# A change to a kernel

A Trainium2 kernel in raw Bass. Each change is traced through the code before it is run; then its result is given, and at the end why.

## The inputs

From the reference program:

~~~python
D_MODEL = 1024
BATCH = 1
SEQ = 2048
DEPTH = 1
N_META = 16
MLA_HEADS = 4
QK_NOPE_DIM = 128
QK_ROPE_DIM = 64
QK_HEAD_DIM = QK_NOPE_DIM + QK_ROPE_DIM
V_HEAD_DIM = 128
Q_LORA_RANK = 256
KV_LORA_RANK = 256
ROPE_THETA = 10000.0
Q_BLOCK = 128
DN_HEADS = 4
DN_HEAD_DIM = 128
DN_WIDTH = DN_HEADS * DN_HEAD_DIM
DN_CONV_WIDTH = 4
DN_CHUNK = 64
MIX_WIDTH = MLA_HEADS * V_HEAD_DIM + DN_WIDTH
IN_COLS = Q_LORA_RANK + KV_LORA_RANK + QK_ROPE_DIM + 3 * DN_WIDTH + DN_WIDTH + 2 * DN_HEADS
D_FF = 2816
FFN_CONV_WIDTH = 3
NORM_EPS = 1e-6
kernel_name = "hymba_mla_gdn_convglu_layer"
_drawn_inputs = setup_inputs
def setup_inputs(seed: int = 0) -> dict:
    key = jax.random.key(seed)
    ks = jax.random.split(key, 26)
    f32 = jnp.float32
    nrm = lambda k, shape, scale: jax.random.normal(k, shape, f32) * scale
    gain = lambda k, shape: 1.0 + 0.02 * jax.random.normal(k, shape, f32)
    Ld = DEPTH
    dt = jnp.exp(jax.random.uniform(ks[14], (Ld, DN_HEADS), f32, math.log(1e-3), math.log(1e-1)))
    return {
        "x": nrm(ks[0], (BATCH, SEQ, D_MODEL), 1.0),
        "meta_tokens": nrm(ks[1], (N_META, D_MODEL), 1.0),
        "attn_norm_w": gain(ks[2], (Ld, D_MODEL)),
        "w_in": nrm(ks[3], (Ld, D_MODEL, IN_COLS), D_MODEL ** -0.5),
        "q_a_norm_w": gain(ks[4], (Ld, Q_LORA_RANK)),
        "w_q_b": nrm(ks[5], (Ld, Q_LORA_RANK, MLA_HEADS * QK_HEAD_DIM), Q_LORA_RANK ** -0.5),
        "kv_a_norm_w": gain(ks[6], (Ld, KV_LORA_RANK)),
        "w_kv_b": nrm(ks[7], (Ld, KV_LORA_RANK, MLA_HEADS * (QK_NOPE_DIM + V_HEAD_DIM)), KV_LORA_RANK ** -0.5),
        "q_norm_w": gain(ks[8], (Ld, QK_HEAD_DIM)),
        "k_norm_w": gain(ks[9], (Ld, QK_HEAD_DIM)),
        "mla_out_norm_w": gain(ks[10], (Ld, V_HEAD_DIM)),
        "dn_conv_w": nrm(ks[11], (Ld, DN_CONV_WIDTH, 3 * DN_WIDTH), DN_CONV_WIDTH ** -0.5),
        "dn_A_log": jnp.log(jax.random.uniform(ks[12], (Ld, DN_HEADS), f32, 1.0, 16.0)),
        "dn_dt_bias": dt + jnp.log(-jnp.expm1(-dt)),
        "dn_out_norm_w": gain(ks[13], (Ld, DN_HEAD_DIM)),
        "w_out": nrm(ks[15], (Ld, MIX_WIDTH, D_MODEL), MIX_WIDTH ** -0.5),
        "ffn_norm_w": gain(ks[16], (Ld, D_MODEL)),
        "w_gate": nrm(ks[17], (Ld, D_MODEL, D_FF), D_MODEL ** -0.5),
        "w_up": nrm(ks[18], (Ld, D_MODEL, D_FF), D_MODEL ** -0.5),
        "ffn_conv_w": nrm(ks[19], (Ld, FFN_CONV_WIDTH, D_FF), FFN_CONV_WIDTH ** -0.5),
        "ffn_conv_b": nrm(ks[20], (Ld, D_FF), 0.01),
        "w_down": nrm(ks[21], (Ld, D_FF, D_MODEL), D_FF ** -0.5),
    }
def setup_inputs(seed=0):
    import zlib
    import numpy as np
    out = dict(_drawn_inputs(seed))
    spreads = {}
    factors = {'q_a_norm_w': 4.972,
     'kv_a_norm_w': 2.909,
     'q_norm_w': 4.541,
     'k_norm_w': 4.69,
     'mla_out_norm_w': 11.256,
     'dn_out_norm_w': 21.721,
     'ffn_norm_w': 4.694,
     'ffn_conv_b': 27.318}
    for name, (base, spread) in spreads.items():
        noise = np.random.default_rng([zlib.crc32(name.encode()), seed]).standard_normal(out[name].shape)
        drawn = base * np.exp(spread * noise) if base else spread * noise
        out[name] = __import__('jax').numpy.asarray(drawn.astype(out[name].dtype))
    for name, factor in factors.items():
        out[name] = (out[name] * factor).astype(out[name].dtype)
    return out
~~~

## The kernel

This version passes the check below. Parts that the changes do not touch are left out, as marked.

~~~python
import collections
from contextlib import ExitStack
import numpy as np
import concourse.bass as bass
from concourse import mybir
F32 = mybir.dt.float32
F32R = mybir.dt.float32r
ALU = mybir.AluOpType
ACT = mybir.ActivationFunctionType
AX = mybir.AxisListType
P = 128
SEQ = 2048
# ... lines 13 to 16 left out
D = 1024
KD = D // P
HEADS = 4
NOPE, ROPE, VD = 128, 64, 128
QK = NOPE + ROPE
HALF = ROPE // 2
LORA = 256
# ... lines 24 to 26 left out
CHUNKS = (DN_PAD + L) // CHUNK
# ... lines 28 to 33 left out
FT = D_FF // P
# ... lines 35 to 61 left out
def steps(eng, n, *parts):
    first, last = min(o for o, _ in parts), max(o for o, _ in parts)
# ... lines 64 to 88 left out
    def sems(self, name, n=2):
        return [self.sem(f"{name}{i}") for i in range(n)]
# ... lines 91 to 100 left out
def stage_project(nc, A, S):
    with ExitStack() as ctx:
# ... lines 103 to 121 left out
        lat_st, first = r.sb("lat_st", [P, 6]), S["q_first"]
# ... lines 123 to 171 left out
        def _(pool):
# ... lines 173 to 192 left out
            for j in range(PAIRS):
                w, to = wd[j % 2], td
# ... lines 195 to 214 left out
        def _(act):
# ... lines 216 to 218 left out
            def front(t):
# ... lines 220 to 226 left out
                act.activation(ss[s][:, 1:2], ss[s][:, 0:1], ACT.Sqrt, bias=eps[:, :],
                               scale=1.0 / D).then_inc(x_root[s], 1)
# ... lines 229 to 330 left out
        def _(pe):
            pe.wait_ge(id_made, 2)
            def turn(t):
# ... lines 334 to 382 left out
def stage_qkv(nc, A, S):
    with ExitStack() as ctx:
# ... lines 385 to 397 left out
        first = S["q_first"]
        def of(t, s):
            return (S["q_lat"][1] if t == 1 else lat[s])[:, :]
        st = [r.sb(f"st{i}", [P, 6]) for i in range(2)]
# ... lines 402 to 434 left out
        turned, qx_ready, kx_ready, stored, v_stored = r.sems("turned"), r.sems("qx_ready"), r.sems("kx_ready"), r.sems("stored"), r.sems("v_stored")
# ... lines 436 to 438 left out
        def _(sp):
# ... lines 440 to 450 left out
            def store(t, s, u):
# ... lines 452 to 454 left out
                for x, to in ((qx, S["qT"]), (kx, S["kT"])):
                    sp.dma_start(to[:, 0:NOPE, cols].rearrange("h d t -> d h t"), x[s][:, 0:4, :]).then_inc(stored[s], 16)
                    for odd in range(2):
                        rows = slice(odd * ROPE, odd * ROPE + ROPE)
                        heads = to.rearrange("(g o) d t -> o g d t", o=2)[odd]
                        sp.dma_start(heads[:, NOPE:QK, cols].rearrange("g d t -> d g t"),
                                     x[s][rows, 4:6, :]).then_inc(stored[s], 16)
# ... lines 462 to 471 left out
            for s in range(2):
                sp.wait_ge(stored[s], 96 * ((TILES + 1 - s) // 2))
# ... lines 474 to 508 left out
        def _(act):
# ... lines 510 to 519 left out
            def latents(t, s, u):
# ... lines 521 to 532 left out
                act.activation(st[s][:, 2:4], st[s][:, 0:2], ACT.Sqrt, bias=eps[:, :],
                               scale=1.0 / LORA).then_inc(lat_root[s], 1)
# ... lines 535 to 562 left out
            def roots(t, s, u):
                act.wait_ge(sums_all[s], u + 1)
                act.activation(hs[s][:, 1, :], hs[s][:, 0, :], ACT.Sqrt, bias=eps[:, :],
                               scale=1.0 / QK).then_inc(roots_made[s], 1)
            def out(t, s, u):
                act.wait_ge(turned[s], u + 1)
                if u:
                    act.wait_ge(stored[s], 96 * u)
# ... lines 571 to 578 left out
        def _(dve):
# ... lines 580 to 583 left out
            def latents(t, s, u):
# ... lines 585 to 587 left out
                dve.reciprocal(st[s][:, 4:6], st[s][:, 2:4]).then_inc(lat_inv[s], 1)
# ... lines 589 to 618 left out
            def scale(t, s, u):
# ... lines 620 to 629 left out
            def out_nope(t, s, u):
                dve.wait_ge(turned[s], u + 1)
                if u:
                    dve.wait_ge(stored[s], 96 * u)
# ... lines 634 to 683 left out
def plain(n, *parts):
    first, last = min(o for o, _ in parts), max(o for o, _ in parts)
    for t in range(-last, n - first):
        for o, part in parts:
            if 0 <= t + o < n:
                part(t + o, (t + o) % 2, (t + o) // 2)
def gates(nc, ctx, A, S, bank, ident, id_made):
    r = Room(nc, ctx, "gt")
    W = NC * 2
# ... lines 693 to 697 left out
    tri, same, only = kqT[:, 0, :], kqT[:, 1, :], [kqT[:, 2 + i, :] for i in range(2)]
    ones = r.sb("ones", [P, 1])
# ... lines 700 to 713 left out
    pA, pB, pC = bank[:, 0:2 * W], bank[:, 2 * W:4 * W], bank[:, 4 * W:4 * W + P]
    pool_step, cleared, masks, loaded = r.sem("pool_step"), r.sem("cleared"), r.sem("masks"), r.sem("loaded")
    chain_v, chain_a = r.sem("chain_v"), r.sem("chain_a")
    sums, turned, stored = r.sem("sums"), r.sem("turned"), r.sem("stored")
    def load(pool):
        assert DN_PAD + N_META == CHUNK
        pool.wait_ge(cleared, 1)
        rows = S["tok"][:, TOKW - 2 * HEADS:TOKW]
        for hh in range(2):
            pool.dma_start(ab[hh * C2:hh * C2 + C2, 1:CHUNKS, :],
                          rows[N_META:L, :].rearrange("(c i) e -> i c e", i=CHUNK)).then_inc(loaded, 16)
            pool.dma_start(ab[hh * C2 + DN_PAD:hh * C2 + C2, 0, :], rows[0:N_META, :]).then_inc(loaded, 16)
        pool.dma_start(bias[:, :], A["dn_dt_bias"][0:1, :].to_broadcast([P, HEADS])).then_inc(loaded, 16)
        pool.dma_start(a_log[:, :], A["dn_A_log"][0:1, :].to_broadcast([P, HEADS])).then_inc(loaded, 16)
    def finished(act):
        act.wait_ge(stored, 16)
    def cleared_made(pool):
        pool.memset(ab[:, :, :], 0.0).then_inc(pool_step, 1)
        pool.wait_ge(pool_step, 1)
        pool.memset(ones[:, :], 1.0).then_inc(cleared, 1)
# ... lines 734 to 752 left out
    def decays(act):
# ... lines 754 to 756 left out
        act.activation(e1[:, :, :], xabs[:, :, :], ACT.Exp, scale=-1.0).then_inc(chain_a, 1)
# ... lines 758 to 766 left out
        for hh in range(2):
            o = act.activation(egl[:, :, :, hh].rearrange("p c g -> p (c g)"), pB[:, hh * W:(hh + 1) * W], ACT.Exp)
        o.then_inc(chain_a, 1)
    def ends(act):
# ... lines 771 to 776 left out
        act.dma_start(S["gcr"], gct).then_inc(stored, 16)
    def vectors(dve):
        n = [0]
        def step(ins, wait=True):
# ... lines 781 to 796 left out
        for hh in range(2):
# ... lines 798 to 801 left out
        for hh in range(2):
            o = dve.memset(g[hh * C2:hh * C2 + 32, 0, :], 0.0)
        step(o)
        for hh in range(2):
# ... lines 806 to 809 left out
        for hh in range(2):
# ... lines 811 to 816 left out
    def products(pe):
# ... lines 818 to 823 left out
        pe.matmul(pB[:, W:2 * W], only[1], gf, start=True, stop=True).then_inc(sums, 1)
    def turn(pe):
# ... lines 826 to 845 left out
        for hh in range(2):
# ... lines 847 to 870 left out
def stage_conv(nc, A, S):
    with ExitStack() as ctx:
# ... lines 873 to 895 left out
        out_act, out_dve, stored, y_stored = r.sem("out_act"), r.sem("out_dve"), r.sem("stored"), [r.sem("y_stored0"), S["cv_y_stored1"]]
# ... lines 897 to 910 left out
        def _(sp):
# ... lines 912 to 922 left out
            def load_delta():
                loaded = S["dn_loaded0"]
                gates_finished(sp)
                sp.wait_ge(stored, 16 * TURNED)
# ... lines 927 to 930 left out
                for hh in range(2):
                    for c in range(2):
                        sp.dma_start(S["dn_kv0"][HALVES[hh], c, :, :], rows[hh, :, c]).then_inc(loaded, 16)
                g_rows = S["gcr"][0:UNITS, :]
                for hh in range(2):
                    sp.dma_start(S["dn_grow0"][HALVES[hh], :, :],
                                 g_rows[:, HALVES[hh]].unsqueeze(0).to_broadcast([C2, UNITS, C2])).then_inc(loaded, 16)
# ... lines 938 to 945 left out
            def store_turned(t, s, u):
                if t < TURNED:
                    sp.wait_ge(out_act, ACT_QUADS * (t + 1))
                    sp.dma_start(S["dtok"][:, t * P:t * P + P].rearrange("(j p) d -> p j d", p=P), ob[:, :, :]).then_inc(stored, 16)
# ... lines 950 to 963 left out
        def _(act):
# ... lines 965 to 989 left out
            def copy(q):
                blocks = QUADS[q][1]
                def run(t, s, u):
                    if t >= TURNED:
                        return
                    if t and q == 0:
                        act.wait_ge(stored, 16 * t)
# ... lines 997 to 1011 left out
        def _(dve):
# ... lines 1013 to 1053 left out
            def out(q):
                blocks = QUADS[q][1]
                def run(t, s, u):
                    if t >= TURNED:
                        return
                    if t and q == 1:
                        dve.wait_ge(stored, 16 * t)
# ... lines 1061 to 1068 left out
        def _(pe):
# ... lines 1070 to 1094 left out
            def turn(q):
                blocks = QUADS[q][1]
                def run(t, s, u):
# ... lines 1098 to 1110 left out
                    for n, j in enumerate(map(int, blocks)):
# ... lines 1112 to 1120 left out
            plain(MT, (0, multiply(0, 0)), (-2, turn(3)), (0, multiply(0, 1)), (-2, turn(4)), (0, multiply(0, 2)),
                  (0, multiply(1, 0)), (-1, turn(0)), (0, multiply(1, 1)), (-1, turn(1)), (0, gates_part(gates_products)),
                  (0, multiply(1, 2)), (0, gates_part(gates_turn)), (-1, turn(2)))
# ... lines 1124 to 1134 left out
DT = -(-CHUNKS // 2)
UNITS = 4
NC = 2 * DT
GLB, NGC, ED, BETA = range(4)
KINDS = 4
C2 = P // 2
HALVES = (slice(0, C2), slice(C2, P))
Q_LOG = -0.5 * float(np.log(P))
def stage_delta(nc, A, S):
    with ExitStack() as ctx:
        r = Room(nc, ctx, "dn")
# ... lines 1146 to 1151 stand in the diff
        kv = [S["dn_kv0"]] + [r.sb(f"kv{i}", [P, 2, 4, P]) for i in range(1, LOADS)]
        grow = [S["dn_grow0"]] + [r.sb(f"grow{i}", [P, UNITS, C2]) for i in range(1, LOADS)]
        gall = [S["dn_gall0"]] + [r.sb(f"gall{i}", [P, UNITS, P]) for i in range(1, LOADS)]
        sqk = r.sb("sqk", [P, UNITS, P])
        sqq = r.sb("sqq", [P, 2, HEADS, C2])
        ss = [r.sb(f"ss{i}", [P, 2 * UNITS]) for i in range(2)]
        lg = [r.sb(f"lg{i}", [P, 2 * UNITS]) for i in range(2)]
        rr = [r.sb(f"rr{i}", [P, 2 * UNITS]) for i in range(2)]
        scs = [r.sb(f"scs{i}", [P, 3, UNITS]) for i in range(2)]
        kscale = [r.sb(f"kscale{i}", [P, UNITS]) for i in range(2)]
        qscale = [r.sb(f"qscale{i}", [P, UNITS]) for i in range(2)]
        offs = [r.sb(f"offs{i}", [P, 2, UNITS, C2]) for i in range(2)]
        dec = r.sb("dec", [P, 2, UNITS, C2])
        egr = r.sb("egr", [P, UNITS, P])
        kbg = [r.sb(f"kbg{i}", [P, UNITS, P]) for i in range(2)]
        vb = [r.sb(f"vb{i}", [P, UNITS, P]) for i in range(2)]
        nn = r.sb("nn", [P, 2, UNITS, C2])
        xx = [r.sb(f"xx{i}", [P, UNITS, 2, C2]) for i in range(2)]
        nt = [r.sb(f"nt{i}", [P, STEPS, UNITS, C2]) for i in range(2)]
        pr = r.sb("pr", [P, UNITS, C2])
        qt = [r.sb(f"qt{i}", [P, UNITS, 2, C2]) for i in range(2)]
        qk = [r.sb(f"qk{i}", [P, UNITS, C2]) for i in range(2)]
        kd = [r.sb(f"kd{i}", [P, UNITS, P]) for i in range(2)]
        wt = [r.sb(f"wt{i}", [P, 2, UNITS, C2]) for i in range(2)]
        uu = [r.sb(f"uu{i}", [P, UNITS, P]) for i in range(2)]
        st = [r.sb(f"st{i}", [P, HEADS, P]) for i in range(2)]
        vn = [r.sb(f"vn{i}", [P, 2, P]) for i in range(2)]
        osb = [r.sb(f"osb{i}", [P, 2, P]) for i in range(2)]
        pK = r.ps("pK", [P, UNITS, 2, C2])
        pB = r.ps("pB", [P, 512])
        pX = [r.ps(f"pX{i}", [P, 512]) for i in range(2)]
        pS = [r.ps(f"pS{i}", [P, 4, P]) for i in range(2)]
        pU = r.ps("pU", [P, UNITS, P])
# ... lines 1185 to 1191 stand in the diff
            r.sems(x) for x in ("small_ready", "kscale_ready", "offs_ready", "dec_strict", "dec_causal", "egr_ready"))
        late_ready, scaled, kk, n_ready, qk_ready = (r.sems(x) for x in ("late_ready", "scaled", "kk", "n_ready", "qk_ready"))
        bt_done, bt_out, x_part, x0_ready, x1_ready, nt_ready = (
# ... lines 1195 to 1202 stand in the diff
            for hh in range(2):
                for c in range(2):
                    queue.dma_start(kv[t % LOADS][HALVES[hh], c, :, :], rows[hh, :, c]).then_inc(loaded[t % LOADS], 16)
        @block.sync
        def _(sp):
            def load(t, s, u):
                if t == 0:
                    return
                if t == 1:
                    sp.wait_ge(S["cv_y_stored1"], 16 * HEADS)
                if t >= LOADS:
                    sp.wait_ge(late_ready[(t - LOADS) % 2], (t - LOADS) // 2 + 1)
# ... lines 1215 to 1219 left out
                for hh in range(2):
                    sp.dma_start(grow[t % LOADS][HALVES[hh], :, :],
                                 g_rows[:, HALVES[hh]].unsqueeze(0).to_broadcast([C2, UNITS, C2])).then_inc(loaded[t % LOADS], 16)
                sp.dma_start(gall[t % LOADS][:, :, :].rearrange("p u n -> p (u n)"),
                             g_rows.rearrange("u n -> (u n)").unsqueeze(0).to_broadcast([P, UNITS * P])).then_inc(loaded[t % LOADS], 16)
            def load_attention(t, s, u):
                if t in (4, 5):
# ... lines 1227 to 1230 left out
                    for half in HALVES:
                        sp.dma_start(f(S["at_qr_lo"][n][half, :]), S["qT"][h, NOPE:QK, cols]).then_inc(S["at_q_loaded"][n], 16)
                if 6 <= t < 6 + AT_GROUPS:
# ... lines 1234 to 1236 left out
                    for half in HALVES:
                        sp.dma_start(S["at_kr_raw"][half, cols], S["kT"][0, NOPE:QK, cols]).then_inc(S["at_loaded"]["kr"][g], 16)
                    sp.dma_start(f(S["at_v"][:, AT_QB * g:AT_QB * g + AT_QB, 1, :]),
                                 S["v"][0, at:at + AT_GW, :].rearrange("(j p) d -> p j d", p=P)).then_inc(S["at_loaded"]["v"][g], 16)
                if t == 6 + AT_GROUPS:
                    for n, name in enumerate(("qT", "kT")):
# ... lines 1243 to 1248 left out
            def store(c):
                def run(t, s, u):
                    sp.wait_ge(o_out[c], t + 1)
                    rows = S["o_dn"][bass.ds(t * P + c * CHUNK, CHUNK), :].rearrange("t (g h d) -> h t g d", h=2, d=P)
                    for hh in range(2):
                        sp.dma_start(rows[hh], osb[c][HALVES[hh], :, :]).then_inc(stored[c], 16)
                return run
            plain(DT, (LOADS, load), (-1, store(0)), (-1, store(1)), (0, load_attention))
            for c in range(2):
                sp.wait_ge(stored[c], 32 * DT)
        @block.gpsimd
        def _(pool):
            pool.memset(st[0][:, :, :], 0.0).then_inc(state_clear, 1)
# ... lines 1262 to 1278 left out
            def late(t, s, u):
                pool.wait_ge(o_out[1], t - 1) if t > 1 else None
# ... lines 1281 to 1285 left out
                pool.tensor_tensor(qt[s][:, :, :, :].rearrange("p (c g) h i -> p c (g h) i", c=2), qT,
                                   egr[:, :, :].rearrange("p (c g) (h i) -> p c (g h) i", c=2, h=2),
                                   ALU.mult).then_inc(late_ready[s], 1)
            def scale(t, s, u):
# ... lines 1290 to 1299 left out
            def start(half, t, s, u, ready):
                pool.tensor_tensor(xx[s][:, :, half, :], nn[:, half, :, :],
                                   level_of[0][:, :].unsqueeze(1).to_broadcast([P, UNITS, C2]), ALU.mult).then_inc(x_part[half], 1)
                pool.wait_ge(x_part[half], t + 1)
                pool.tensor_tensor(xx[s][:, :, half, :], xx[s][:, :, half, :],
                                   ident[:, :].unsqueeze(1).to_broadcast([P, UNITS, C2]), ALU.add).then_inc(ready[s], 1)
# ... lines 1306 to 1318 left out
        def _(act):
            act.preload_act_table_set("natural_log_exp_and_others")
            def square(t, s, u):
# ... lines 1322 to 1324 left out
                act.activation(sqq[:, :, :, :], kqT[t % LOADS][:, HEADS:, :].rearrange("p m (c i) -> p c m i", c=2),
                               ACT.Square).then_inc(squared[s], 1)
            def inverse(t, s, u):
                act.wait_ge(sums[s], u + 1)
                act.wait_ge(late_ready[s], u)
                act.activation(lg[s][:, :], ss[s][:, :], ACT.Ln, bias=eps[:, :]).then_inc(logs[s], 1)
                act.wait_ge(logs[s], u + 1)
                act.activation(rr[s][:, :], lg[s][:, :], ACT.Exp, scale=-0.5).then_inc(roots[s], 1)
            def strict(t, s, u):
# ... lines 1334 to 1338 left out
                for un in range(UNITS):
                    o = act.activation(dec[:, 0, un, :], offs[s][:, 0, un, :], ACT.Exp, bias=scs[s][:, 0, un:un + 1], scale=-1.0)
                o.then_inc(dec_strict[s], 1)
            def causal(t, s, u):
                act.wait_ge(qk_ready[1 - s], u + s)
                for un in range(UNITS):
                    o = act.activation(dec[:, 1, un, :], offs[s][:, 1, un, :], ACT.Exp, bias=scs[s][:, 2, un:un + 1])
                o.then_inc(dec_causal[s], 1)
            def row_decay(t, s, u):
                act.wait_ge(loaded[t % LOADS], 128 * (t // LOADS + 1))
                act.wait_ge(late_ready[1 - s], u + s)
                act.activation(egr[:, :, :], gall[t % LOADS][:, :, :], ACT.Exp, bias=q_log[:, :]).then_inc(egr_ready[s], 1)
            def turned(t, s, u):
# ... lines 1352 to 1354 left out
                act.activation(nn[:, 1, :, :], pB[:, 0:UH].rearrange("p (u n) -> p u n", n=C2), ACT.Copy).then_inc(bt_out[s], 1)
            def level(lv):
                def run(t, s, u):
                    for c in range(2):
                        act.wait_ge(p_done[c], STEPS * t + lv)
                        act.activation(pr[:, 2 * c:2 * c + 2, :], pP[c], ACT.Copy).then_inc(p_out[c], 1)
                return run
            def out(c):
                def run(t, s, u):
                    act.wait_ge(o_done[c], t + 1)
# ... lines 1365 to 1371 stand in the diff
                act.wait_ge(w_done[s], u + 1)
                act.wait_ge(ws[1], t - 1) if t > 1 else None
                for hh in range(2):
                    o = act.activation(wt[s][:, hh, :, :].rearrange("p u n -> p (u n)"),
                                       pS[hh][:, 2:4, :].rearrange("p g n -> p (g n)"), ACT.Copy)
                o.then_inc(w_out[s], 1)
            plain(DT, (0, level(1)), (1, strict), (0, level(2)), (0, level(3)), (-1, out(0)), (0, level(4)), (1, turned),
                  (2, square), (1, causal), (0, level(5)), (1, row_decay), (-1, out(1)), (0, w_part), (2, inverse))
        @block.vector
        def _(dve):
            dve.wait_ge(state_clear, 1)
            def square_sums(t, s, u):
# ... lines 1384 to 1387 left out
                dve.tensor_copy(ss[s][:, UNITS:], pB[:, UH:UH + UNITS]).then_inc(sums[s], 1)
# ... lines 1389 to 1394 left out
            def attention(t, s, u):
                dve.wait_ge(dec_causal[s], u + 1)
                dve.wait_ge(o_done[1], t - 1) if t > 1 else None
                dve.tensor_tensor(qk[s][:, :, :], pK[:, :, 1, :], dec[:, 1, :, :], ALU.mult).then_inc(qk_ready[s], 1)
# ... lines 1399 to 1409 left out
            def u_part(t, s, u):
                dve.wait_ge(u_done[s], 2 * u + 2)
                dve.tensor_copy(uu[s][:, :, :], pU[:, :, :]).then_inc(u_out[s], 1)
            def values(c):
                def run(t, s, u):
                    if c == 0:
                        dve.wait_ge(u_out[s], u + 1)
                    dve.wait_ge(ws[c], t + 1)
                    dve.wait_ge(o_done[c], t)
                    dve.tensor_tensor(vn[c][:, :, :], uu[s][:, 2 * c:2 * c + 2, :], pV, ALU.subtract).then_inc(v_ready[c], 1)
                return run
# ... lines 1421 to 1430 stand in the diff
                            o = dve.scalar_tensor_tensor(
                                out=st[1 - c][:, 2 * gg + hh, :], in0=st[c][:, 2 * gg + hh, :],
                                scalar=egl[:, bass.ds(2 * t + c, 1), gg, hh], in1=pS[hh][:, gg, :],
                                op0=ALU.mult, op1=ALU.add)
                    o.then_inc(s_ready[c], 1)
                return run
            plain(DT, (-1, values(0)), (0, level(1)), (-1, state(0)), (0, level(2)), (1, strict), (0, level(3)),
                  (-1, values(1)), (0, level(4)), (-1, state(1)), (0, level(5)), (2, square_sums), (1, attention), (0, u_part))
        @block.tensor
        def _(pe):
            pe.wait_ge(state_clear, 1)
            def q_norm(t, s, u):
                pe.wait_ge(squared[s], u + 1)
                pe.wait_ge(sums[1 - s], u + s)
                if t >= 1:
# ... lines 1446 to 1453 stand in the diff
                pe.wait_ge(qk_ready[1 - s], u + s)
                for c in range(2):
                    cols = slice(c * CHUNK, c * CHUNK + CHUNK)
                    for gg in range(2):
                        for hh in range(2):
                            m = pe.matmul(pK[HALVES[hh], 2 * c + gg, :, :], kqT[t % LOADS][:, 2 * gg + hh, cols],
                                          kqT[t % LOADS][:, 2 * gg + hh::HEADS, cols], start=True, stop=True)
                m.then_inc(kk[s], 1)
            def turn(t, s, u):
# ... lines 1463 to 1465 left out
                for un in range(UNITS):
                    for rows in HALVES:
                        m = pe.matmul(pB[rows, un * C2:un * C2 + C2], nn[rows, 0, un, :], ident[rows, :], start=True, stop=True)
                m.then_inc(bt_done[s], 1)
            def first(lv):
                def run(t, s, u):
                    if lv == 1:
                        pe.wait_ge(x0_ready[s], u + 1)
                    pe.wait_ge(nt_ready[s], STEPS * u + lv)
                    for c in range(2):
                        pe.wait_ge(x_step[c], STEPS * t + lv - 1)
                        if STEPS * t + lv > 1:
                            pe.wait_ge(p_out[c], STEPS * t + lv - 1)
                        for un in (2 * c, 2 * c + 1):
                            for rows in HALVES:
                                m = pe.matmul(pP[c][rows, un % 2, :], nt[s][rows, lv - 1, un, :], xx[s][rows, un, 0, :],
                                              start=True, stop=True)
                        m.then_inc(p_done[c], 1)
                return run
            def second(lv):
                def run(t, s, u):
                    if lv == 1:
                        pe.wait_ge(x1_ready[s], u + 1)
                    for c in range(2):
                        pe.wait_ge(p_out[c], STEPS * t + lv)
                        for un in (2 * c, 2 * c + 1):
                            if lv < STEPS:
                                for rows in HALVES:
                                    pe.matmul(pQ[c][rows, un % 2, 0, :], xx[s][rows, un, 1, :], pr[rows, un, :], start=True, stop=True)
                            for rows in HALVES:
                                m = pe.matmul(pQ[c][rows, un % 2, 1, :], pr[rows, un, :], xx[s][rows, un, 1, :], start=True, stop=True)
                        m.then_inc(q_done[c], 1)
# ... lines 1498 to 1504 stand in the diff
                        for rows in HALVES:
                            m = pe.matmul(pU[rows, un, :], xx[s][rows, un, 1, :], vb[s][rows, un, :], start=True, stop=True)
# ... lines 1507 to 1514 stand in the diff
                def run(t, s, u):
                    if c == 0:
                        pe.wait_ge(w_out[s], u + 1)
                        pe.wait_ge(s_ready[1], t)
                        pe.wait_ge(v_ready[1], t)
                    else:
                        pe.wait_ge(s_ready[0], t + 1)
                        pe.wait_ge(v_ready[0], t + 1)
                    for gg in range(2):
                        for hh, rows in enumerate(HALVES):
# ... lines 1525 to 1561 stand in the diff
        r = Room(nc, ctx, "at")
        QB, GW, GROUPS, ORDER, key_part = AT_QB, AT_GW, AT_GROUPS, AT_ORDER, at_key_part
        NG = len(ORDER)
        STEPS = [QB * (g + 1) + 1 for _, g in ORDER]
        SCALE = float(QK) ** -0.5
        NPS, NPT, NPX = 3, 3, 3
        WIDEST = [max(N_META + P * (QB * g + i + 1) for _, g in ORDER[x::2] for i in range(QB)) for x in range(2)]
        def cut(i):
            nb = i + 1
# ... lines 1571 to 1598 left out
        TURN = {x: i for i, x in enumerate([(0, 0)] + [x for n in range(NG) for m in range(STEPS[n]) for x in turns(n, m)]
# ... lines 1600 to 1629 left out
        rows = [[r.sb(f"row{i}_{j}", [P, WIDEST[i] - P * (QB - 1 - j)]) for j in range(QB)] for i in range(2)]
# ... lines 1631 to 1645 left out
        pS = [r.ps(f"pS{i}", [P, 512]) for i in range(NPS)]
        pT = [r.ps(f"pT{i}", [P, QB, P]) for i in range(NPT)]
        pO = [r.ps(f"pO{i}", [P, GW]) for i in range(2)]
# ... lines 1649 to 1656 left out
        o_copied, inverted, o_done, m_stored = (r.sem(x) for x in ("o_copied", "inverted", "o_done", "m_stored"))
        stored = [r.sem("stored0"), S["wo_stored"]]
        block = ctx.enter_context(nc.Block())
        @block.sync
        def _(sp):
            def load_q(n):
# ... lines 1663 to 1668 left out
                for half in HALVES:
                    sp.dma_start(f(qr_lo[s][half, :]), S["qT"][h, NOPE:QK, cols]).then_inc(q_loaded[s], 16)
            def load_part(h, what, g):
# ... lines 1672 to 1684 left out
                else:
                    for half in HALVES:
                        sp.dma_start(kr_raw[half, cols], S["kT"][h, NOPE:QK, cols]).then_inc(loaded[what][g], 16)
# ... lines 1688 to 1700 left out
            sp.wait_ge(stored[0], 16 * (LAST_HEAD // 2 + 1))
            sp.dma_start(first_y[:, 0:DNW], S["o_mla"][0:P, :]).then_inc(S["wo_y_loaded"][0], 16)
            for half, of in ((1, S["o_dn"][DN_PAD + P:DN_PAD + 2 * P, :]), (0, S["o_mla"][P:2 * P, :])):
                sp.dma_start(S["wo_y1"][:, half * HEADS:(half + 1) * HEADS, :], of.rearrange("t (h d) -> t h d", d=P)).then_inc(
                    S["wo_y_loaded"][1], 16)
        @block.gpsimd
        def _(pool):
# ... lines 1708 to 1733 left out
            for n, (h, g) in enumerate(ORDER):
                at = N_META + GW * g
                pool.wait_ge(o_done, n + 1)
                pool.dma_start(S["o_mla"][at:at + GW, h * VD:h * VD + VD].rearrange("(i p) d -> p i d", p=P),
                               o_sb[n % 2][:, :, :]).then_inc(stored[n % 2], 16)
# ... lines 1739 to 1747 left out
            pool.wait_ge(stored[0], 16 * NG // 2)
            pool.wait_ge(m_stored, 16)
        @block.scalar
        def _(act):
# ... lines 1752 to 1777 left out
            def exp(n, i):
# ... lines 1779 to 1781 left out
                row, st = rows[n % 2][i], stat[n % 2]
                act.activation(row[:, 0:w], row[:, 0:w], ACT.Exp, bias=st[:, 0, i:i + 1],
                               accum_out=st[:, 1, i:i + 1]).then_inc(p_ready, 1)
# ... lines 1785 to 1791 left out
            def outputs(n):
                act.wait_ge(pv_done, SB[n + 1])
                if n >= 2:
                    act.wait_ge(t_done, TURN[n - 2, None] + 1)
                act.activation(oT[n % 2][:, :], pO[n % 2][:, :], ACT.Copy).then_inc(o_copied, 1)
# ... lines 1797 to 1801 left out
            def first_gate(i):
# ... lines 1803 to 1807 left out
                act.activation(ez[i], first_z[i], ACT.Exp, scale=-1.0).then_inc(step["z_exp"], 1)
# ... lines 1809 to 1811 left out
            def first_roots():
                act.wait_ge(step["eps_set"], 1)
                act.wait_ge(step["summed"], 1)
                act.activation(out_st[:, 1, :], out_st[:, 0, :], ACT.Ln, bias=eps[:, :], scale=1.0 / P).then_inc(step["log"], 1)
                act.wait_ge(step["log"], 1)
                act.activation(out_st[:, 2, :], out_st[:, 1, :], ACT.Exp, scale=-0.5).then_inc(step["rooted"], 1)
# ... lines 1818 to 1841 left out
            act.activation(om[:, :, :], pO[0][0:N_META, :].rearrange("p (h d) -> p h d", h=HEADS), ACT.Copy).then_inc(meta_act, 1)
# ... lines 1843 to 1862 left out
        def _(dve):
# ... lines 1864 to 1916 left out
            def norm(n):
                dve.wait_ge(t_done, TURN[n, None] + 1)
                dve.wait_ge(inverted, n + 1)
                if n >= 2:
                    dve.wait_ge(stored[n % 2], 16 * (n // 2))
                dve.tensor_tensor(o_sb[n % 2][:, :, :], pT[TURN[n, None] % NPT][:, :, :],
                                  stat[n % 2][:, 2, :].unsqueeze(2).to_broadcast([P, QB, VD]), ALU.mult).then_inc(o_done, 1)
# ... lines 1924 to 1996 left out
        def _(pe):
# ... lines 1998 to 2014 left out
            def turn(n, m):
                x = TURN[n, m]
                if x >= NPT:
                    pe.wait_ge(t_used, x - NPT + 1 - outs_until(x - NPT))
                    if outs_until(x - NPT):
                        pe.wait_ge(o_done, outs_until(x - NPT))
# ... lines 2021 to 2087 left out
    rows = [k_lo[:, i * D:(i + 1) * D] for i in range(2)] + [
        v[:, 4 * i:4 * i + 4, :, :].rearrange("p j x d -> p (j x d)") for i in range(4)]
# ... lines 2090 to 2097 left out
def stage_out(nc, A, S):
    with ExitStack() as ctx:
        r = Room(nc, ctx, "ot")
        NH = 2 * HEADS
# ... lines 2102 to 2106 left out
        T_RING = 3
# ... lines 2108 to 2120 left out
        st = [r.sb(f"st{i}", [P, 3, NH]) for i in range(2)]
# ... lines 2122 to 2126 left out
        U_RING = 6
# ... lines 2128 to 2134 left out
        pU = r.ps("pU", [P, KD, P])
# ... lines 2136 to 2144 left out
        xn_ready, xn_turned, u_out = (r.sems(x) for x in ("xn_ready", "xn_turned", "u_out"))
# ... lines 2146 to 2181 left out
        def _(pool):
# ... lines 2183 to 2208 left out
            def store(t, s, n):
                pool.wait_ge(u_out[s], n + 1)
# ... lines 2211 to 2220 left out
        def _(act):
# ... lines 2222 to 2226 left out
            def opened(t, s, u):
# ... lines 2228 to 2230 left out
                act.activation(ez[s][:, :], z[s][:, :], ACT.Exp, scale=-1.0).then_inc(z_exp[s], 1)
# ... lines 2232 to 2236 left out
            def roots(t, s, u):
                act.wait_ge(summed[s], seen(s, u + 1))
                act.activation(st[s][:, 1, :], st[s][:, 0, :], ACT.Ln, bias=eps[:, :], scale=1.0 / P).then_inc(logs[s], 1)
# ... lines 2240 to 2242 left out
                act.activation(st[s][:, 2, :], st[s][:, 1, :], ACT.Exp, scale=-0.5).then_inc(rooted[s], 1)
# ... lines 2244 to 2253 left out
            def u_part(t, s, n):
# ... lines 2255 to 2260 left out
                act.activation(u[t % U_RING][:, :, :], pU[:, :, :], ACT.Copy).then_inc(u_out[s], 1)
            def norm2(t, s, u):
# ... lines 2263 to 2266 left out
                act.activation(st2[s][:, 1:2], st2[s][:, 0:1], ACT.Ln, bias=eps[:, :], scale=1.0 / D).then_inc(h2_log[s], 1)
# ... lines 2268 to 2283 left out
        def _(dve):
# ... lines 2285 to 2303 left out
            def scale(t, s, u):
# ... lines 2305 to 2313 left out
            def join(t, s, n):
# ... lines 2315 to 2317 left out
                x, v, to = u[(t - 4) % U_RING], u[t % U_RING], t_out[c % T_RING]
# ... lines 2319 to 2354 left out
        def _(pe):
            pe.wait_ge(id_made, 2)
            def turn(t, s, u):
# ... lines 2358 to 2393 left out
GS_ORDER = ("S1", "S2", "S3", "S4", "A11", "A12", "A22")
TD_ORDER = (0, 2, 1, 3)
Down = collections.namedtuple("Down", "loads first_a scalar split_a first_b vector tensor second_split second_count")
def down_parts(nc, ctx, A, S, pM, mem, after, U, bank_out):
# ... lines 2398 to 2428 left out
    def out_place(n):
        _, i, p = outs[n]
        row, col = OUT_CORNER[i]
        first = p // 4 * 1024 + row * 512 + p % 4 * P
        return first, slice(col * N, col * N + N)
    def load_b(sp, b, j):
# ... lines 2435 to 2443 left out
        else:
            ft, half = 2 * j + int(name[1]) - 1, int(name[2]) - 1
# ... lines 2446 to 2463 left out
    def scalar(act):
        def load_y(n):
            first, cols = out_place(n)
# ... lines 2467 to 2469 left out
        def store_y(n):
            first, cols = out_place(n)
# ... lines 2472 to 2598 left out
def stage_gate_up(nc, A, S):
    with ExitStack() as ctx:
# ... lines 2601 to 2604 left out
        HALO = TAPS - 1
# ... lines 2606 to 2622 left out
        GW = P // GROUPS
# ... lines 2624 to 2695 left out
        def _(sp):
# ... lines 2697 to 2719 left out
            def store_g(n):
                sb, j = n // PAIRS, n % PAIRS
                sp.wait_ge(g_made, 4 * (n + 1))
                for row, col, name in G_CORNERS:
                    to = S["gs"][GS_ORDER.index(name), :, 4 * sb:4 * sb + 4, j, :]
                    sp.dma_start(to, acc[:, row, col, :].rearrange("p (t n) -> p t n", n=P)).then_inc(g_stored, 16)
            def store_combined(n):
                sb, j = n // PAIRS, n % PAIRS
                sp.wait_ge(g_combined, 4 * (n + 1))
                for c in range(4):
                    to = S["gs"][GS_ORDER.index(f"S{c + 1}"), :, 4 * sb:4 * sb + 4, j, :]
# ... lines 2731 to 2755 left out
        def _(pool):
# ... lines 2757 to 2774 left out
            def products(n):
# ... lines 2776 to 2799 left out
            def store_last(n):
                sb, j = n // PAIRS, n % PAIRS
                pool.wait_ge(g_made, 4 * (n + 1))
                for row, col, name in G_CORNERS:
                    to = S["gs"][GS_ORDER.index(name), :, 4 * sb:4 * sb + 4, j, :]
# ... lines 2805 to 2808 left out
                for c in range(4):
                    to = S["gs"][GS_ORDER.index(f"S{c + 1}"), :, 4 * sb:4 * sb + 4, j, :]
# ... lines 2811 to 2813 left out
        def _(act):
# ... lines 2815 to 2837 left out
            def before(n):
# ... lines 2839 to 2841 left out
                if halo_set(n):
                    act.wait_ge(halo_done, n + 1)
                    first = bank(2 * n + 1, 0)[:, 2 * P:2 * P + 2 * HALO].rearrange("p (r t) -> p r t", t=HALO)
                else:
                    j = n % PAIRS
                    act.wait_ge(halo_kept, j + 1)
                    first = halo[:, 2 * j:2 * j + 2, :]
                act.activation(gb[:, :, 0:HALO], first, ACT.Copy).then_inc(halo_out, 1)
            def convolve(n, row):
# ... lines 2851 to 2863 left out
                act.activation(acc[:, row, :, :].rearrange("p c n -> p (c n)"), gb[:, row, HALO:], ACT.Identity,
                               bias=taps[:, TAPS * FT + ft:TAPS * FT + ft + 1],
                               scale=taps[:, HALO * FT + ft:HALO * FT + ft + 1]).then_inc(conv_begun[row], 1)
# ... lines 2867 to 3175 left out
    S = {name: nc.dram_tensor(f"scr_{name}", shape, F32, kind="Internal").ap() for name, shape in SCRATCH.items()}
# ... lines 3177 to 3186 left out
~~~

## The check

Each version is built for the chip and then run in the instruction-level simulator with its race detector on. The run must end, and the outputs must be finite and agree with the reference within bounds. A version can fail by a data race, a semaphore race, a deadlock, NaN or inf, wrong values, a read of memory that it has not written, or a refusal by the build. The simulator fills memory that was never written with NaN and refuses most reads of bytes that still belong to an earlier tile.

## Change 1, to the kernel above

~~~diff
--- before.py
+++ after.py
@@ -1146,6 +1146,7 @@
         UH = UNITS * C2
         STEPS = LEVELS - 1
         LOADS = 3
+        QUARTERS = ((0, 0), (1, 1), (0, 1), (1, 0))
         level_of, ident, off, eps, q_log, ones = (S[f"dn_{x}"] for x in ("level", "ident", "off", "eps", "q_log", "ones"))
         sc, egl = S["sc"], S["egl"]
         kqT = [S["dn_kqT0"]] + [r.sb(f"kqT{i}", [P, 2 * HEADS, P]) for i in range(1, LOADS)]
@@ -1185,7 +1186,8 @@
         pW = r.ps("pW", [P, 512])
         pP = [p[:, 0:P].rearrange("p (u n) -> p u n", n=C2) for p in pX]
         pQ = [p[:, P:3 * P].rearrange("p (u x n) -> p u x n", u=2, x=2) for p in pX]
-        pO, pV = pU[:, 0:2, :], pW[:, 0:2 * P].rearrange("p (g n) -> p g n", g=2)
+        pV, pO1 = (pW[:, i * 2 * P:(i + 1) * 2 * P].rearrange("p (g n) -> p g n", g=2) for i in range(2))
+        pO = [pU[:, 0:2, :], pO1]
         state_clear, loaded = r.sem("state_clear"), [S["dn_loaded0"]] + r.sems("loaded", LOADS - 1)
         squared, qn_done, sums, logs, roots = (r.sems(x) for x in ("squared", "qn_done", "sums", "logs", "roots"))
         small_ready, kscale_ready, offs_ready, dec_strict, dec_causal, egr_ready = (
@@ -1195,8 +1197,8 @@
             r.sems(x) for x in ("bt_done", "bt_out", "x_part", "x0_ready", "x1_ready", "nt_ready"))
         p_done, p_out, q_done, x_step = (r.sems(x) for x in ("p_done", "p_out", "q_done", "x_step"))
         u_done, w_done, u_out, w_out = (r.sems(x) for x in ("u_done", "w_done", "u_out", "w_out"))
-        ws, v_ready, ks, s_ready, o_done, o_out, stored = (
-            r.sems(x) for x in ("ws", "v_ready", "ks", "s_ready", "o_done", "o_out", "stored"))
+        ws, qs, v_ready, ks, s_ready, o_done, o_out, stored = (
+            r.sems(x) for x in ("ws", "qs", "v_ready", "ks", "s_ready", "o_done", "o_out", "stored"))
         block = ctx.enter_context(nc.Block())
         def load_rows(queue, t):
             rows = S["dtok"][t * P:t * P + P, :].rearrange("(c t) (e h d) -> h t c e d", c=2, h=2, d=P)
@@ -1365,7 +1367,7 @@
                     act.wait_ge(stored[c], 32 * t)
                     for gg in range(2):
                         un = 2 * c + gg
-                        o = act.activation(osb[c][:, gg, :], pO[:, gg, :], ACT.Copy, scale=qscale[s][:, un:un + 1])
+                        o = act.activation(osb[c][:, gg, :], pO[c][:, gg, :], ACT.Copy, scale=qscale[s][:, un:un + 1])
                     o.then_inc(o_out[c], 1)
                 return run
             def w_part(t, s, u):
@@ -1421,10 +1423,7 @@
             def state(c):
                 def run(t, s, u):
                     dve.wait_ge(ks[c], t + 1)
-                    if c == 0:
-                        dve.wait_ge(o_done[1], t)
-                    else:
-                        dve.wait_ge(o_done[0], t + 1)
+                    dve.wait_ge(qs[1 - c], t + c)
                     dve.wait_ge(s_ready[1 - c], t + c)
                     for gg in range(2):
                         for hh in range(2):
@@ -1446,8 +1445,8 @@
                     pe.wait_ge(bt_out[1 - s], u + s)
                 for un in range(UNITS):
                     c, gg = un // 2, un % 2
-                    m = pe.matmul(pB[:, UH + un:UH + un + 1], sqq[:, c, 2 * gg:2 * gg + 2, :].rearrange("p h i -> p (h i)"),
-                                  ones[:, :], start=True, stop=True)
+                    for hh, rows in enumerate(HALVES):
+                        m = pe.matmul(pB[rows, UH + un:UH + un + 1], sqq[:, c, 2 * gg + hh, :], ones[:, :], start=True, stop=True)
                 m.then_inc(qn_done[s], 1)
             def products(t, s, u):
                 pe.wait_ge(loaded[t % LOADS], 128 * (t // LOADS + 1))
@@ -1498,7 +1497,7 @@
                 return run
             def final(t, s, u):
                 pe.wait_ge(scaled[s], u + 1)
-                pe.wait_ge(o_out[1], t)
+                pe.wait_ge(o_out[0], t)
                 for c in range(2):
                     pe.wait_ge(x_step[c], STEPS * (t + 1))
                     for un in (2 * c, 2 * c + 1):
@@ -1507,8 +1506,9 @@
                     m.then_inc(u_done[s], 1)
                 pe.wait_ge(s_ready[1], t)
                 for un in range(UNITS):
-                    for hh, rows in enumerate(HALVES):
-                        m = pe.matmul(pS[hh][:, 2 + un // 2, un % 2 * C2:un % 2 * C2 + C2], kbg[s][rows, un, :],
+                    for hh, half in QUARTERS:
+                        rows, to = HALVES[hh], HALVES[half]
+                        m = pe.matmul(pS[hh][to, 2 + un // 2, un % 2 * C2:un % 2 * C2 + C2], kbg[s][rows, un, to],
                                       xx[s][rows, un, 1, :], start=True, stop=True)
                 m.then_inc(w_done[s], 1)
             def predict(c):
@@ -1525,37 +1525,38 @@
                             m = pe.matmul(pV[rows, gg, :], wt[s][:, hh, 2 * c + gg, :], st[c][:, 2 * gg + hh, :],
                                           start=True, stop=True)
                     m.then_inc(ws[c], 1)
+                    if c == 0:
+                        pe.wait_ge(late_ready[s], u + 1)
+                        pe.wait_ge(u_out[s], u + 1)
+                    pe.wait_ge(o_out[c], t)
+                    for gg in range(2):
+                        for hh, rows in enumerate(HALVES):
+                            m = pe.matmul(pO[c][rows, gg, :], qt[s][:, 2 * c + gg, hh, :], st[c][:, 2 * gg + hh, :], start=(gg == 0),
+                                          stop=False, skip_group_check=True)
+                    m.then_inc(qs[c], 1)
                 return run
             def update(c):
                 def run(t, s, u):
-                    if c == 0:
-                        pe.wait_ge(late_ready[s], u + 1)
                     pe.wait_ge(v_ready[c], t + 1)
                     pe.wait_ge(s_ready[1 - c], t + c)
                     for gg in range(2):
-                        for hh, rows in enumerate(HALVES):
-                            m = pe.matmul(pS[hh][:, gg, :], kd[s][rows, 2 * c + gg, :], vn[c][rows, gg, :], start=True, stop=True)
+                        for hh, half in QUARTERS:
+                            rows, to = HALVES[hh], HALVES[half]
+                            m = pe.matmul(pS[hh][to, gg, :], kd[s][rows, 2 * c + gg, to], vn[c][rows, gg, :], start=True, stop=True)
                     m.then_inc(ks[c], 1)
                 return run
             def outputs(c):
                 def run(t, s, u):
                     if c == 0:
                         pe.wait_ge(qk_ready[s], u + 1)
-                        pe.wait_ge(o_out[1], t)
-                    else:
-                        pe.wait_ge(o_out[0], t + 1)
                     for gg in range(2):
                         for hh, rows in enumerate(HALVES):
-                            pe.matmul(pO[rows, gg, :], qt[s][:, 2 * c + gg, hh, :], st[c][:, 2 * gg + hh, :], start=(gg == 0), stop=False,
-                                      skip_group_check=True)
-                    for gg in range(2):
-                        for hh, rows in enumerate(HALVES):
-                            m = pe.matmul(pO[rows, gg, :], qk[s][rows, 2 * c + gg, :], vn[c][rows, gg, :], start=False, stop=True,
+                            m = pe.matmul(pO[c][rows, gg, :], qk[s][rows, 2 * c + gg, :], vn[c][rows, gg, :], start=False, stop=True,
                                           skip_group_check=True)
                     m.then_inc(o_done[c], 1)
                 return run
-            plain(DT, (0, first(1)), (-1, predict(0)), (0, second(1)), (0, first(2)), (-1, update(0)), (0, second(2)),
-                  (1, products), (0, first(3)), (-1, outputs(0)), (0, second(3)), (-1, predict(1)), (0, first(4)), (1, turn),
+            plain(DT, (0, first(1)), (-1, predict(0)), (1, products), (0, second(1)), (0, first(2)), (-1, update(0)), (0, second(2)),
+                  (0, first(3)), (-1, outputs(0)), (0, second(3)), (-1, predict(1)), (0, first(4)), (1, turn),
                   (0, second(4)), (-1, update(1)), (0, first(5)), (-1, outputs(1)), (0, second(5)), (2, q_norm), (0, final))
 def stage_attention(nc, A, S):
     with ExitStack() as ctx:
~~~

### Trace

1. Hunks in order.
   - A tuple `QUARTERS` is added: ((0,0),(1,1),(0,1),(1,0)).
   - `pV` stays at columns 0..255 of `pW`. A new `pO1` takes columns 256..511 of `pW`, and `pO` becomes `[pU[:, 0:2, :], pO1]`.
   - A semaphore pair `qs` is added.
   - ACT `out(c)` reads `pO[c]`.
   - DVE `state(c)` waits on `qs[1 - c]` at `t + c` in place of `o_done`.
   - `q_norm` splits each 128-column matmul into two of 64 columns.
   - `final` waits `o_out[0]` in place of `o_out[1]`, and its `pS` writes are quartered.
   - `predict(c)` gains waits on `late_ready`, `u_out` and `o_out[c]`, the four query matmuls into `pO[c]`, and `qs`.
   - `update` loses its `late_ready` wait and is quartered.
   - `outputs` loses two `o_out` waits and the query matmuls.
   - `products` moves to after `predict(0)` in the PE list.

2. Shapes and banks. `pW` is `[P, 512]` F32, which is 2048 bytes and exactly one bank. So `pV` (bytes 0..1023) and `pO1` (bytes 1024..2047) are one bank. `pU` is `[P, 4, 128]`, a full bank. The generator unpacks two views into `pV, pO1`, each `[P, 2, 128]`, so the shapes fit.

3. Do the accumulate flags survive the sharing? In `predict(1)` the four `pV` matmuls use `start=True`. Then `pO[1]` with gg=0 starts and clears the bits of the bank in its two quadrants, and gg=1 finds clear bits and overwrites. The two hh halves sit in different quadrants. From there to `outputs(1)` the PE runs `first(4)`, `turn`, `second(4)`, `update(1)` and `first(5)`, which write `pX`, `pB` and `pS`. Nothing clears `pW`, so `start=False` in `outputs(1)` adds correctly. For c=0, `pU` is untouched between `predict(0)` and `outputs(0)`, and `final` comes at the end of the trip. The sums are right.

4. State reuse. `state(0)` of tile t writes `st[1]`, whose last readers are now the matmuls of `predict(1)` of tile t-1. `qs[1]` at t covers them. `state(1)` writes `st[0]`, and `qs[0]` at t+1 covers `predict(0)` of tile t. At t=0 these waits are 0 and 1. `vn[c]` is still guarded by `dve.wait_ge(o_done[c], t)`. Good.

5. Quartered matmuls. Stationary `kbg[s][rows, un, to]` has 64 rows and 64 columns, and the output goes to `pS[hh][to, ...]`. The moving operand starts at the same `rows`. Can different row tiles meet in one bank and quadrant? hh selects both the row half and the bank `pS[hh]`, so row half 0 only writes `pS[0]` and row half 1 only `pS[1]`. The union over the four pairs covers both halves of each. The same holds in `update`. In `q_norm`, `sqq[:, c, 2 * gg + hh, :]` is `[128, 64]` and its output is `pB[rows, ...]`, the same values as before.

6. Deadlock. `predict(0)` for tile t-1 in trip t waits `u_out` (DVE `u_part` of trip t-1, after PE `final` of that trip) and `late_ready`, whose Pool order is left out. It also waits `o_out[0]` at t-1, from ACT `out(0)` of tile t-2 in trip t-1. `products` for tile t+1 waits `qk_ready` of tile t, made by `attention` in trip t-1. `final` of tile t waits `o_out[0]` at t, from ACT `out(0)` of tile t-1 in trip t, fed by `outputs(0)` earlier on the PE. No cycle shows in the printed lines.

7. Now the shared bank `pW`. In `predict(1)` the order is the four `pV` matmuls, `m.then_inc(ws[c], 1)`, `pe.wait_ge(o_out[c], t)`, then four matmuls into `pO[1]`. At t=0 that wait is 0. At a middle tile, say t=5, it needs five `out(1)` runs, of tiles 0..4; the last belongs to the previous trip. So the query writes can follow at once. What reads `pV`? DVE `values(1)`: `dve.wait_ge(ws[c], t + 1)`, `dve.wait_ge(o_done[c], t)`, then the subtract with `pV` as input. It is released by the same `ws[1]` increment that precedes the query matmuls. Does either side wait for the other? `values` has no `qs` wait, and the query matmuls have no `v_ready[1]` wait. So the PE writes columns 256..511 of `pW` on partitions 0..127 while DVE may read columns 0..255 of the same bank and quadrants. The PSUM page of the Trainium skill says disjoint columns of one bank and quadrant still collide, and that the guard must be by bank and quadrant.

8. Does c=0 show the same? There the query matmuls write `pU`, a different bank from `pV`, and `u_out` has already released `pU` from `u_part`. That side is clean.

9. A second meeting on `pW`: `outputs(1)` of tile t increments `o_done[1]`, and ACT `out(1)` then reads `pO1`. The next trip's `predict(0)` writes `pV` after `w_out[s]`, `s_ready[1]` and `v_ready[1]`, none of which follows `out(1)` of tile t. ACT runs `out(1)` before `w_part` in a trip, but the `w_out` needed for tile t+1 does come from the `w_part` issued after that `out(1)`. ACT is a strict FIFO queue, which makes overlap here unlikely, so this one largely closes.

10. How does the surrounding code treat such pairs? `final` waits `s_ready[1]` at t before writing `pS` columns 2:4, while `state` reads columns 0:2 of that bank. The earlier `outputs(1)` wrote `pU`, away from `pV`. So bank-wide guards exist elsewhere, and the pair of step 7 lacks one.

11. Weighing: flags, state reuse, quartering and waits hold. What remains is `values(1)` on DVE reading `pV` against the PE's `pO[1]` writes in the same bank, released by one increment with nothing between them. It occurs on every tile from the first, and overlap is the natural timing, since four matmuls run just as DVE wakes. The forecast is a PSUM bank conflict.

Verdict before the run: it fails with a data race (chance of passing: 10 in 100).

### Result

The version failed with a data race.

~~~text
PsumBankConflict: PSUM bank conflict (core 0): DVE READ(dn_pW) and the earlier PE WRITE(dn_pW) both use PSUM bank 7, partitions 0-31, and nothing orders them: the earlier instruction is PE instruction #4209 and engine DVE is only synchronized with PE instructions through #4206.
Prior Instruction I-10631 :  PE Matmult out=[dt.float32@dn_pW_set+384:[[512, 64], [1, 128]]] in=[dt.float32@dn_st1_set+256:[[512, 128], [1, 128]], dt.float32@dn_qt0_set+384:[[512, 128], [1, 64]]] start_tensor_calc=False stop_tensor_calc=False tile_size=(128, 64) tile_position=(0, 0) 
Current Instruction I-9336 : DVE TensorTensor wait:S[dn_o_done1]>=0 out=[dt.float32@dn_vn1_set:[[256, 128], [1, 256]]] in=[dt.float32@dn_uu0_set+256:[[512, 128], [1, 256]], dt.float32@dn_pW_set:[[512, 128], [1, 256]]] op=AluOpType.subtract  update:S[dn_v_ready1]++1
~~~

## Trying a fix

Step 7 found it. PE #4209, `I-10631`, is a query matmul into `dn_pW_set+384`, column 384 of `pO1`. DVE `I-9336` is `values(1)` reading `pV`, synchronized only through #4206. `predict(1)` lacks a wait for `v_ready[1]` before writing bank 7 again.

~~~diff
--- before.py
+++ after.py
@@ -1529,4 +1529,6 @@
                         pe.wait_ge(late_ready[s], u + 1)
                         pe.wait_ge(u_out[s], u + 1)
+                    else:
+                        pe.wait_ge(v_ready[1], t + 1)
                     pe.wait_ge(o_out[c], t)
                     for gg in range(2):
~~~

`values(1)` now finishes before the PE writes `pO1`, and `update(1)` still precedes `out(1)`. The new risk is a cycle. However, on DVE `values(1)` directly follows `level(3)`, which `first(4)` likely awaits anyway, and its `ws[1]`, `o_done[1]` and `u_out` come earlier. The next `predict(0)` is ordered behind `out(1)` by `w_out`. A second fault in left-out lines, or around the other new waits, is the remaining doubt. Chance of passing: 85 in 100.

The patched version passed the check.

The pass confirms that waiting for `v_ready[1]` in `predict(1)` orders `values(1)` before the `pO1` writes, and that the simulator meets no deadlock, though the patched version was not run on a chip. This cures the fault. It gives up the overlap of the tile's second query matmuls with `values(1)`. Raising `ws[1]` on the last query matmul is another place, untested. That `first(4)` waits for `level(3)` rested on left-out lines. "Column 384 of `pO1`" is wrong: 384 is the column of `pW`, which is column 128 of `pO1`, the first of its second slice (`gg` = 1).

## Why change 1 failed

The deciding rule is the PSUM page's: order engines by bank and quadrant, not by address. That page measures `PSUM_COLLISION` and wrong reads at disjoint columns too, so such an overlap does harm on a chip. Before the change `pW` held only `pV` in the printed lines, and the outputs went to `pU`, so `ws[1]` released DVE with no later matmul of `predict(1)` entering the bank.

The trace in hindsight. The forecast was right, and step 7 decided it.

Step 9 is false in "none of which follows `out(1)` of tile t". ACT lists `(-1, out(1))` before `(0, w_part)`, so `w_out` for tile t+1 follows `out(1)` of tile t in the same trip, and the next `predict(0)` waits for it. By ACT's strict FIFO the doubt closes fully, not "largely"; the patched version keeps `pO1` in `pW` and passes.

Step 4 is inexact in "last readers": among PE readers of `st[1]` it is right, but DVE `state(1)` of tile t-1 reads `st[1]` later still, as `in0=st[c]`, and `dve.wait_ge(s_ready[1 - c], t + c)` covers that. Its conclusion stands.

Step 6 rested on left-out Pool lines for `late_ready`. The patched version keeps that wait, the quartered matmuls and the moved `products`, so in the simulator these neither deadlock nor race. "Natural timing" in step 11 is a guess.

To carry over. When a change puts a second PSUM tile into the spare columns of a bank, or moves matmuls ahead of a reader, check every engine's access to that whole bank and quadrant: a semaphore raised before the new writes frees the reader to collide with them, unless another wait orders the two.
